# A change to a kernel

A Trainium2 kernel in Tile for eight cores. Each change is traced through the code before it is run; then its result is given, and at the end why.

## The reference

~~~python
import jax, jax.numpy as jnp
from jax import lax
import numpy as np
D_MODEL = 1024
BATCH = 1
SEQ = 512
DEPTH = 2
MEM_LEN = 256
HEAD_DIM = 64
N_SB_HEADS = 8
N_FOX_HEADS = 8
N_MEM_HEADS = 4
MEM_HEAD_DIM = 128
SB_W = N_SB_HEADS * HEAD_DIM
FOX_W = N_FOX_HEADS * HEAD_DIM
MEM_W = N_MEM_HEADS * MEM_HEAD_DIM
N_BRANCH = 3
IN_W = 3 * SB_W + 3 * FOX_W + N_FOX_HEADS + MEM_W
D_FF = ((8 * D_MODEL // 3 + 127) // 128) * 128
Q_BLOCK = 128
RMS_EPS = 1e-6
kernel_name = 'hybrid_sb_fox_mem_macaron'
def _rmsnorm(t, g):
    t32 = t.astype(jnp.float32)
    t32 = t32 * lax.rsqrt(jnp.mean(t32 * t32, axis=-1, keepdims=True) + RMS_EPS)
    return t32.astype(t.dtype) * g
def _swiglu(t, w_gate, w_up, w_down):
    return (jax.nn.silu(t @ w_gate) * (t @ w_up)) @ w_down
def _split_heads(t, n_heads):
    b, s, _ = t.shape
    return t.reshape(b, s, n_heads, -1).transpose(0, 2, 1, 3)
def _merge_heads(t):
    b, h, s, d = t.shape
    return t.transpose(0, 2, 1, 3).reshape(b, s, h * d)
def _query_blocks(t):
    b, h, s = t.shape[:3]
    t = t.reshape((b, h, s // Q_BLOCK, Q_BLOCK) + t.shape[3:])
    return jnp.moveaxis(t, 2, 0)
def _unblock(o):
    nb, b, h, blk, d = o.shape
    return jnp.moveaxis(o, 0, 2).reshape(b, h, nb * blk, d)
def _stick_breaking_attention(q, k, v):
    b, h, s_len, d = q.shape
    scale = d ** -0.5
    key_pos = jnp.arange(s_len)
    def block(args):
        qb, i = args
        z = jnp.einsum('bhqd,bhkd->bhqk', qb, k).astype(jnp.float32) * scale
        q_pos = i * Q_BLOCK + jnp.arange(Q_BLOCK)
        mask = key_pos[None, :] < q_pos[:, None]
        log_beta = jax.nn.log_sigmoid(z)
        log_not = jnp.where(mask, log_beta - z, 0.0)
        log_between = lax.cumsum(log_not, axis=3, reverse=True) - log_not
        w = jnp.where(mask, jnp.exp(log_beta + log_between), 0.0)
        return jnp.einsum('bhqk,bhkd->bhqd', w.astype(v.dtype), v)
    out = lax.map(block, (_query_blocks(q), jnp.arange(s_len // Q_BLOCK)))
    return _unblock(out)
def _forgetting_attention(q, k, v, log_f):
    b, h, s_len, d = q.shape
    scale = d ** -0.5
    key_pos = jnp.arange(s_len)
    c = lax.cumsum(log_f.astype(jnp.float32), axis=2)
    neg = jnp.finfo(jnp.float32).min
    def block(args):
        qb, cb, i = args
        z = jnp.einsum('bhqd,bhkd->bhqk', qb, k).astype(jnp.float32) * scale
        z = z + cb[..., :, None] - c[..., None, :]
        q_pos = i * Q_BLOCK + jnp.arange(Q_BLOCK)
        mask = key_pos[None, :] <= q_pos[:, None]
        p = jax.nn.softmax(jnp.where(mask, z, neg), axis=-1)
        return jnp.einsum('bhqk,bhkd->bhqd', p.astype(v.dtype), v)
    out = lax.map(block, (_query_blocks(q), _query_blocks(c), jnp.arange(s_len // Q_BLOCK)))
    return _unblock(out)
def _memory_attention(q, k, v):
    z = jnp.einsum('bhqd,bhkd->bhqk', q, k).astype(jnp.float32) * (q.shape[-1] ** -0.5)
    p = jax.nn.softmax(z, axis=-1)
    return jnp.einsum('bhqk,bhkd->bhqd', p.astype(v.dtype), v)
def setup_float32(seed: int = 0) -> dict:
    key = jax.random.key(0)
    ks = jax.random.split(key, 32)
    L = DEPTH
    def w(k, shape, fan_in):
        return jax.random.normal(k, shape, jnp.float32) * (fan_in ** -0.5)
    def gain(k, shape):
        return 1.0 + 0.05 * jax.random.normal(k, shape, jnp.float32)
    return {
        'x': jax.random.normal(ks[0], (BATCH, SEQ, D_MODEL), jnp.float32),
        'mem': jax.random.normal(ks[1], (BATCH, MEM_LEN, D_MODEL), jnp.float32),
        'ffn1_pre_g': gain(ks[2], (L, D_MODEL)),
        'ffn1_post_g': gain(ks[3], (L, D_MODEL)),
        'ffn1_w_gate': w(ks[4], (L, D_MODEL, D_FF), D_MODEL),
        'ffn1_w_up': w(ks[5], (L, D_MODEL, D_FF), D_MODEL),
        'ffn1_w_down': w(ks[6], (L, D_FF, D_MODEL), D_FF),
        'mix_pre_g': gain(ks[7], (L, D_MODEL)),
        'mix_post_g': gain(ks[8], (L, D_MODEL)),
        'w_in': w(ks[9], (L, D_MODEL, IN_W), D_MODEL),
        'b_forget': 2.0 + 0.5 * jax.random.normal(ks[10], (L, N_FOX_HEADS), jnp.float32),
        'mem_norm_g': gain(ks[11], (D_MODEL,)),
        'w_mem_kv': w(ks[12], (L, D_MODEL, 2 * MEM_W), D_MODEL),
        'w_gate': w(ks[13], (L, D_MODEL, N_BRANCH * D_MODEL), D_MODEL),
        'b_gate': 0.02 * jax.random.normal(ks[14], (L, N_BRANCH * D_MODEL), jnp.float32),
        'w_br_sb': w(ks[15], (L, SB_W, D_MODEL), SB_W),
        'w_br_fox': w(ks[16], (L, FOX_W, D_MODEL), FOX_W),
        'w_br_mem': w(ks[17], (L, MEM_W, D_MODEL), MEM_W),
        'w_out': w(ks[18], (L, D_MODEL, D_MODEL), D_MODEL),
        'ffn2_pre_g': gain(ks[19], (L, D_MODEL)),
        'ffn2_post_g': gain(ks[20], (L, D_MODEL)),
        'ffn2_w_gate': w(ks[21], (L, D_MODEL, D_FF), D_MODEL),
        'ffn2_w_up': w(ks[22], (L, D_MODEL, D_FF), D_MODEL),
        'ffn2_w_down': w(ks[23], (L, D_FF, D_MODEL), D_FF),
    }
def reference_float32(x, mem, ffn1_pre_g, ffn1_post_g, ffn1_w_gate, ffn1_w_up, ffn1_w_down,
              mix_pre_g, mix_post_g, w_in, b_forget, mem_norm_g, w_mem_kv, w_gate, b_gate,
              w_br_sb, w_br_fox, w_br_mem, w_out,
              ffn2_pre_g, ffn2_post_g, ffn2_w_gate, ffn2_w_up, ffn2_w_down):
    mem_n = _rmsnorm(mem, mem_norm_g)
    split_at = np.cumsum([SB_W, SB_W, SB_W, FOX_W, FOX_W, FOX_W, N_FOX_HEADS])
    h = x
    for l in range(DEPTH):
        f = _swiglu(_rmsnorm(h, ffn1_pre_g[l]), ffn1_w_gate[l], ffn1_w_up[l], ffn1_w_down[l])
        h = h + 0.5 * _rmsnorm(f, ffn1_post_g[l])
        u = _rmsnorm(h, mix_pre_g[l])
        proj = u @ w_in[l]
        q_sb, k_sb, v_sb, q_fx, k_fx, v_fx, f_logit, q_mem = jnp.split(proj, split_at, axis=-1)
        o_sb = _stick_breaking_attention(_split_heads(q_sb, N_SB_HEADS), _split_heads(k_sb, N_SB_HEADS),
                                         _split_heads(v_sb, N_SB_HEADS))
        log_f = jax.nn.log_sigmoid((f_logit + b_forget[l]).astype(jnp.float32)).transpose(0, 2, 1)
        o_fx = _forgetting_attention(_split_heads(q_fx, N_FOX_HEADS), _split_heads(k_fx, N_FOX_HEADS),
                                     _split_heads(v_fx, N_FOX_HEADS), log_f)
        k_mem, v_mem = jnp.split(mem_n @ w_mem_kv[l], 2, axis=-1)
        o_mem = _memory_attention(_split_heads(q_mem, N_MEM_HEADS), _split_heads(k_mem, N_MEM_HEADS),
                                  _split_heads(v_mem, N_MEM_HEADS))
        g_sb, g_fx, g_mem = jnp.split(jax.nn.sigmoid(u @ w_gate[l] + b_gate[l]), N_BRANCH, axis=-1)
        merged = (g_sb * (_merge_heads(o_sb) @ w_br_sb[l])
                  + g_fx * (_merge_heads(o_fx) @ w_br_fox[l])
                  + g_mem * (_merge_heads(o_mem) @ w_br_mem[l]))
        h = h + _rmsnorm(merged @ w_out[l], mix_post_g[l])
        f = _swiglu(_rmsnorm(h, ffn2_pre_g[l]), ffn2_w_gate[l], ffn2_w_up[l], ffn2_w_down[l])
        h = h + 0.5 * _rmsnorm(f, ffn2_post_g[l])
    return h
_drawn_inputs = setup_float32
def setup_float32(seed=0):
    import zlib
    import numpy as np
    out = dict(_drawn_inputs(seed))
    spreads = {}
    factors = {'mem_norm_g': 5.854, 'b_gate': 7.169}
    for name, (base, spread) in spreads.items():
        noise = np.random.default_rng([zlib.crc32(name.encode()), seed]).standard_normal(out[name].shape)
        drawn = base * np.exp(spread * noise) if base else spread * noise
        out[name] = __import__('jax').numpy.asarray(drawn.astype(out[name].dtype))
    for name, factor in factors.items():
        out[name] = (out[name] * factor).astype(out[name].dtype)
    return out
def setup_inputs():
    return {k: jnp.asarray(v).astype(jnp.bfloat16) for k, v in setup_float32(0).items()}
def reference(**inputs):
    out = reference_float32(**{k: v.astype(jnp.float32) for k, v in inputs.items()})
    return jax.tree.map(lambda v: v.astype(jnp.bfloat16), out)
~~~

## The kernel

This version passes the check below. Parts that the changes do not touch are left out, as marked.

~~~python
# ... lines 1 to 3 stand in the diff
from concourse import mybir
AF = mybir.ActivationFunctionType
ALU = mybir.AluOpType
AX = mybir.AxisListType
BF = mybir.dt.bfloat16
F32 = mybir.dt.float32
ET = mybir.EngineType
GROUPS = [list(range(8))]
CORES = ("core_a", "core_b", "hbm")
HID = 352
HT = (128, 128, 96)
# ... lines 15 to 20 stand in the diff
    return {
        "ffn1_w_gate": col, "ffn1_w_up": col, "ffn1_w_down": row,
        "ffn2_w_gate": col, "ffn2_w_up": col, "ffn2_w_down": row,
# ... lines 24 to 26 left out
def _constants():
# ... lines 28 to 37 left out
    spread[:8] = (np.arange(8)[:, None] == (b // 16))
    packed = np.concatenate([ident, tri_incl, mask_fox, mask_sb, keep_sb, neg_tri, neg_one, spread], 1)
# ... lines 40 to 55 stand in the diff
        s.n, s.succ, s.done, s.path = len(self.steps), [], None, 0.0
        for d in s.deps:
# ... lines 58 to 122 stand in the diff
    packed, same = _constants()
    packed_d = nc.inline_tensor(packed, name="cpacked")
    same_d = nc.inline_tensor(same, name="csame")
    pid = nc.partition_id()
    plan = Planner(dict(ps=8, t512=8, F=4, uc=2, hid=4, G=4, oa=4, S=4, wt=4, PT=3, pn=3, pm=4))
    def PE(cols, fn, deps, **k):
        return plan.add("PE", cols * 0.00053 + 0.02, fn, deps, **k)
    def DV(dur, fn, deps, **k):
        return plan.add("DVE", dur, fn, deps, **k)
    def AC(dur, fn, deps, **k):
# ... lines 133 to 138 stand in the diff
        tc.sbuf_pool(name="act", bufs=4) as ap,
        tc.sbuf_pool(name="persist", bufs=1) as hp,
        tc.psum_pool(name="ps", bufs=8) as pp,
        tc.manual_schedule(engines={ET.PE, ET.DVE, ET.Activation, ET.Pool, ET.SP}),
    ):
        def ps(dt=F32):
            return pp.tile([128, 512 if dt == F32 else 1024], dt, name="ps", tag="ps")
        last_pe = [None]
        def mm(dst, lhsT, rhs, s, e):
            last_pe[0] = nc.tensor.matmul(dst, lhsT, rhs, start=s, stop=e)
        def transpose(dst, src):
            nc.tensor.transpose(dst, src, ident)
        nc.scalar.preload_act_table_set("natural_log_exp_and_others")
        XC = {0: ap.tile([128, 1024], BF, name="xc0", tag="t512", bufs=8)}
# ... lines 153 to 155 left out
        g0 = cp.tile([128, 1024], BF, name="g0")
        nc.scalar.dma_start(out=g0[:], in_=ins["ffn1_pre_g"][0:1, :].partition_broadcast(128).rearrange("p a b -> p (a b)"))
        G = cp.tile([128, 128], F32, name="G")
# ... lines 159 to 172 left out
        def small_loads():
# ... lines 174 to 178 left out
            for i, n in enumerate(gnames):
                nc.gpsimd.dma_start(out=graw[:, i, :, :], in_=ins[n].rearrange("l (q e) -> q l e", q=8))
            nc.gpsimd.dma_start(out=G[:], in_=same_d[:, :])
# ... lines 182 to 187 stand in the diff
            def fn():
                for dst, src in dmas():
                    d = nc.sync.dma_start(out=dst, in_=src)
                    if pace and last_pe[0] is not None:
                        tc.add_manual_dep(
                            d.ins, last_pe[0].ins.name,
                            mybir.DependencyInfo(mybir.DependencyClass.Sync, mybir.DependencyReason.DATA),
                            reason="pace the weight loads")
            s = plan.add("SP", max(0.6, dur * (2.0 if pace else 1.0)), fn, deps, lat=2.2, name=name, rank=rank)
# ... lines 197 to 204 stand in the diff
                t["u"] = wp.tile([128, 8 * HID + 32], BF, name=f"wu{l}{f}", tag="wu", bufs=2)
                t["d"] = wp.tile([128, 3, 1024], BF, name=f"wd{l}{f}", tag="wd", bufs=2)
                for x in "gu":
                    nc.gpsimd.memset(t[x][:, 8 * HID:], 0.0)
                W[l, f] = t
            a = PL(0.3, alloc, deps, lat=0.1)
# ... lines 211 to 226 stand in the diff
            t["qm"] = wqm = wp.tile([128, 8, 128], BF, name=f"wqm{l}")
            t["ga"] = wga = wp.tile([128, 8, 3, 128], BF, name=f"wga{l}")
            t["mk"] = wmk = wp.tile([128, 8, 192], BF, name=f"wmk{l}")
            t["br"] = wbr = wp.tile([128, 3, 4, 128], BF, name=f"wbr{l}")
            t["o"] = wo = wp.tile([128, 1024], BF, name=f"wo{l}")
            braw = wp.tile([128, 4], BF, name=f"braw{l}")
# ... lines 233 to 254 stand in the diff
                for rr in range(0, 8, 4):
                    r["br"].append(load(128 * 512, lambda b=b, n=n, rr=rr: [
# ... lines 257 to 259 left out
        memraw = wp.tile([128, 2, 1024], BF, name="memraw")
        mg = wp.tile([128, 1024], BF, name="mg")
        gains = cp.tile([128, 6, 2, 128], BF, name="gains")
        def gain(i):
            pt = ps()
# ... lines 265 to 267 left out
        H = [hp.tile([128, 128], F32, name=f"H{c}") for c in range(NC)]
        MH = [hp.tile([128, 1], F32, name=f"MH{c}") for c in range(NC)]
        U = [hp.tile([128, 8, 8, 16], BF, name=f"U{c}") for c in range(NC)]
# ... lines 271 to 277 stand in the diff
            cell = {}
            def ld():
                if c:
                    XC[c] = ap.tile([128, 1024], BF, name=f"xc{c}", tag="t512", bufs=8)
                    nc.sync.dma_start(out=XC[c][:], in_=ins["x"][0, c * 128:(c + 1) * 128, :])
            d = [plan.add("SP", 0.8, ld, (), lat=2.0, acq="t512", rank=(250.0, 150.0, 140.0)[c - 1]) if c else PL(0.01, ld, (), lat=3.4, acq="t512")]
            def sq():
                cell["j"] = ap.tile([128, 1024], BF, name="fj", tag="F")
                cell["st"] = ap.tile([128, 3], F32, name="st0", bufs=12)
                nc.scalar.activation(cell["j"][:], XC[c][:], AF.Square, accum_out=cell["st"][:, 0:1])
                act_ln(cell["st"][:, 1:2], cell["st"][:, 0:1], bias=eps[:], scale=1.0 / 1024)
                nc.scalar.activation(cell["st"][:, 2:3], cell["st"][:, 1:2], AF.Exp, scale=-0.5)
            s = AC(1.4, sq, d, acq="F", rel="F")
# ... lines 291 to 298 stand in the diff
                if h == 0:
# ... lines 300 to 316 stand in the diff
            h = PL(0.4, lambda: nc.gpsimd.tensor_copy(H[c][:], XR[:, c, :]), [small], rank=-20)
            def sq():
                cell["j"] = ap.tile([128, 128], F32, name="junk")
                cell["st"] = ap.tile([128, 1], F32, name="sti", bufs=12)
                nc.vector.scalar_tensor_tensor(cell["j"][:], XR[:, c, :], 1.0, XR[:, c, :], op0=ALU.mult, op1=ALU.mult, accum_out=cell["st"][:])
            s = DV(0.25, sq, [small], rank=-20)
            def g():
                cell["p"] = ps()
                mm(cell["p"][:, 0:1], G[:], cell["st"][:], True, True)
            m = PE(128, g, [s], acq=1, rank=-20)
            e = DV(0.1, lambda: nc.vector.tensor_copy(MH[c][:], cell["p"][:, 0:1]), [m], rel=1, rank=-20)
            return [h, e]
        holder = {}
        first_sems = [16]
        def exchange(c, F, deps, post, pre):
            cell = holder[c] = {}
            third = post[0] == 1
            def rs():
                with tc.collective(replica_groups=GROUPS, shared_outs=[FR[c][:], U[c][:]] + ([OA[c][:]] if third else []), shared_ins=[F()[:]], sems=first_sems.pop() if first_sems else 3 if third else 2, stream=f"s{c}") as cc:
                    cell["cc"] = cc
                    r = cc.sems[-1]
                    inc = cc.remote_dma_broadcast_einops(
                        FR[c][:], F()[:], remote_sem=r,
                        reduce="R (S i) (j e) -> S (j i) e", sizes=dict(i=16, j=8), op=ALU.add)
                    cc.wait_inc(r, inc, acquire=[FR[c][:]], acquire_for_writing=[F()[:]])
            s = PL(0.8, rs, deps, lat=4.3, rel="F")
# ... lines 343 to 356 stand in the diff
                n = 3
                def hw():
                    nc.vector.scalar_tensor_tensor(cell["j"][:], H[c][:], 2.0, cell["w"][:], op0=ALU.mult, op1=ALU.mult, accum_out=cell["st"][:, 1:2])
# ... lines 360 to 366 stand in the diff
            sg = PE(256, g, last, acq=1)
            def r1():
# ... lines 369 to 371 left out
            if pre is not None:
# ... lines 373 to 382 left out
                sh = DV(0.22, lambda: nc.vector.scalar_tensor_tensor(
                    H[c][:], cell["w"][:], cell["r"][:, 1:2], H[c][:], op0=ALU.mult, op1=ALU.add), [s1, sm])
                def r2():
                    act_ln(cell["r"][:, 2:3], MH[c][:], bias=eps[:])
                    nc.scalar.activation(cell["r"][:, 3:4], cell["r"][:, 2:3], AF.Exp, scale=-0.5)
# ... lines 388 to 403 stand in the diff
                        U[c][:].rearrange("p r k i -> p r (k i)"), cell["us"][:], remote_sem=cc.sems[-2], repeat="R p f -> S p R f")
                    cc.wait_inc(cc.sems[-2], inc, acquire=[U[c][:]], acquire_for_writing=[cell["us"][:]])
# ... lines 406 to 410 left out
            sh = DV(0.22, hb, [s1])
            full = U[c][:].rearrange("p r k i -> p (r k i)")
            def ag():
# ... lines 414 to 417 left out
                cc.wait_inc(cc.sems[-2], inc, acquire=[U[c][:]], acquire_for_writing=[cell["hb"][:]])
            sa = PL(0.2, ag, [sh], lat=2.6)
# ... lines 420 to 480 stand in the diff
                cell = {}
                def sq(t=t, cell=cell):
                    j = ap.tile([128, 1024], BF, name="fj", tag="F")
                    st = cell["st"] = ap.tile([128, 3], F32, name="st0", bufs=12)
# ... lines 485 to 491 stand in the diff
                    if t == 0:
                        mtc["mt"] = cp.tile([128, 8, 256], BF, name="mt", tag="gm")
                    cell["p"] = ps(BF)
                    for k in range(8):
                        transpose(cell["p"][:, k * 128:(k + 1) * 128], memraw[:, t, k * 128:(k + 1) * 128])
                p = PE(1024, tr, [s] + gdep + ev, acq=1)
                def e(h, t=t, cell=cell):
# ... lines 499 to 505 stand in the diff
                wmk = W[l]["mk"]
                cell = {}
# ... lines 508 to 515 left out
                def e1(l=l, cell=cell):
                    nc.vector.tensor_copy(KM[l][:], cell["p"][:, 0:256])
                    nc.vector.tensor_copy(VM[l][:].rearrange("p t c -> p (t c)"), cell["p"][:, 256:384])
# ... lines 519 to 532 left out
        def mixer(c, l, udep, memdep):
            cell = {"nmm": 1}
            t = W[l]
            wl = WL[l]
            cols = slice(c * 128, c * 128 + 128)
            nk = (c + 1) * 128
# ... lines 539 to 548 left out
                nc.scalar.mul(QF[l][0:64, cols], cell["pq"][64:128, 0:128], 0.125)
            def ev3():
# ... lines 551 to 557 stand in the diff
                cell["uc"] = ap.tile([128, 8, 8, 16], BF, name="uc", bufs=2)
                nc.vector.tensor_copy(cell["uc"][:], U[c][:].rearrange("p r k i -> p k r i"))
            s = DV(0.35, ucopy, udep, acq="uc")
            def pv():
                cell["pv"] = ps()
                for k in range(8):
                    mm(cell["pv"][:, 0:129], cell["uc"][:, k, :, :].rearrange("p r i -> p (r i)"), t["v"][:, k, 0:129], k == 0, k == 7)
            p = PE(1040, pv, [s] + wl["v"], acq=1, rel="uc")
            def f1():
                cell["fl"] = ap.tile([128, 4], F32, name="fl", bufs=12)
                nc.scalar.activation(cell["fl"][:, 0:1], cell["pv"][:, 128:129], AF.Exp, scale=-1.0, bias=t["nb"][:, 0:1])
            s = AC(0.2, f1, [p] + wl["nb"])
            def f2():
                a = cell["fl"]
                nc.vector.tensor_scalar(a[:, 0:1], a[:, 0:1], 1e18, None, op0=ALU.min)
                nc.vector.tensor_scalar(a[:, 1:2], cell["pv"][:, 128:129], -1.0, t["nb"][:, 0:1], op0=ALU.mult, op1=ALU.add)
            s2 = DV(0.2, f2, [s])
            sv = DV(0.2, lambda: nc.vector.tensor_copy(V[l][:, c, :], cell["pv"][:, 0:128]), [p, s2], rel=1)
# ... lines 576 to 603 left out
                cell["pm"] = ps()
# ... lines 605 to 607 left out
            def evm():
                cell["qm"] = ap.tile([128, 128], BF, name="qm", bufs=6)
# ... lines 610 to 630 left out
            def z2():
                z = cell["z2"] = ps()
                S = cell["S"]
# ... lines 634 to 644 left out
            def softmax(key, n, scale, p, tag):
                st = {}
                def m1():
                    st["t"] = ap.tile([128, 4], F32, name="smt", bufs=12)
# ... lines 649 to 651 left out
                def m2():
                    st["e"] = ap.tile([128, 512], F32, name="pe", tag="t512", bufs=8)
                    nc.scalar.activation(st["e"][:, 0:n], cell[key][:, 0:n], AF.Exp, bias=st["t"][:, 1:2], scale=scale, accum_out=st["t"][:, 2:3])
                s = AC(0.15 + n * 0.00085, m2, [s], rel=1, acq="t512")
                def m3():
                    nc.vector.reciprocal(st["t"][:, 3:4], st["t"][:, 2:3])
                    cell[key + "p"] = ap.tile([128, 512 if tag == "pn" else 256], BF, name=tag, bufs=3 if tag == "pn" else 4)
# ... lines 659 to 665 left out
            sfx = softmax("zf", nk, 1.0, p, "pn")
            def zm():
                cell["zm"] = ps()
                mm(cell["zm"][:, 0:256], cell["qm"][:], KM[l][:], True, True)
            p = PE(256, zm, [sqm] + memdep, acq=1)
# ... lines 671 to 686 stand in the diff
                    mm(po[0:64, 0:128], V[l][:, kb, 0:64], cell["wt"][:, kb * 128:(kb + 1) * 128], kb == 0, kb == c)
                for kb in range(c + 1):
# ... lines 689 to 711 left out
            sg = []
# ... lines 713 to 742 left out
            ev = two_banks(c, cell, lambda h: [(cell["acc"][:], t["o"][:, h * 512:(h + 1) * 512])], [s] + wl["o"])
            return (lambda: cell["F"]), ev
        load_ffn(0, 1, pace=False)
        gdep = []
        gpe = {}
        for i in range(6):
            def gm(i=i):
                gpe[i] = ps()
                mm(gpe[i][:, 0:256], spread[0:8, :], graw[:, i, :, :].rearrange("p l e -> p (l e)"), True, True)
            p = PE(256, gm, [small], acq=1, rank=-20)
# ... lines 753 to 771 stand in the diff
            if l == 0:
# ... lines 773 to 783 stand in the diff
            if l == 0:
                load_ffn(1, 2, deps=done)
        total = plan.run()
        print("planned", total)
~~~

## The check

Each version is built for the chip and then run in the instruction-level simulator with its race detector on. The run must end, and the outputs must be finite and agree with the reference within bounds. A version can fail by a data race, a semaphore race, a deadlock, NaN or inf, wrong values, a read of memory that it has not written, or a refusal by the build. The simulator fills memory that was never written with NaN and refuses most reads of bytes that still belong to an earlier tile. Tile gives a tile its slot at its first write; tiles of one tag take their slots in the order in which the code first writes them, while other ready work may be reordered; a deadlock over slots is found when the kernel is built.

## Change 1, to the kernel above

~~~diff
--- before.py
+++ after.py
@@ -1,3 +1,5 @@
+import heapq
+import random
 import ml_dtypes
 import numpy as np
 import concourse.bass as bass
@@ -15,6 +17,7 @@
 NEG = -1.0e30
 NC = 4
 SKEW = 5.0
+TRIALS = 1
 def input_shard_spec():
     col = (None, None, CORES)
     row = (None, CORES, None)
@@ -40,16 +43,16 @@
     same = (a % 16 == b % 16).astype(np.float32) / 1024.0
     return packed.astype(ml_dtypes.bfloat16), same.astype(np.float32)
 class Step:
-    __slots__ = ("eng", "dur", "fn", "deps", "acq", "rel", "lat", "succ", "path", "n", "done", "name", "rank", "pri")
+    __slots__ = ("eng", "dur", "fn", "deps", "acq", "rel", "lat", "succ", "path", "n", "done", "name", "rank", "stage")
 class Planner:
     def __init__(self, limits):
         self.steps = []
         self.limits = dict(limits)
-        self.bonus = 0.0
+        self.stage = ("all", None)
     def add(self, eng, dur, fn, deps=(), acq=0, rel=0, lat=0.2, name="", rank=0.0):
         s = Step()
         s.eng, s.dur, s.fn, s.lat, s.name, s.rank = eng, dur, fn, lat, name, rank
-        s.pri = self.bonus
+        s.stage = self.stage
         s.acq = {"ps": acq} if isinstance(acq, int) and acq else dict.fromkeys(acq.split(), 1) if acq else {}
         s.rel = {"ps": rel} if isinstance(rel, int) and rel else dict.fromkeys(rel.split(), 1) if rel else {}
         s.deps = [d for d in deps if d is not None]
@@ -58,65 +61,100 @@
             d.succ.append(s)
         self.steps.append(s)
         return s
+    def simulate(self, pri):
+        order = []
+        left = [len(s.deps) for s in self.steps]
+        at = [0.0] * len(self.steps)
+        ready = {}
+        for s in self.steps:
+            if not s.deps:
+                ready.setdefault(s.eng, []).append(s)
+        free = {}
+        have = dict(self.limits)
+        events = [0.0]
+        t = 0.0
+        rels = []
+        end_all = 0.0
+        while len(order) < len(self.steps):
+            t = heapq.heappop(events)
+            while events and events[0] <= t + 1e-9:
+                t = heapq.heappop(events)
+            while rels and rels[0][0] <= t + 1e-9:
+                for k in heapq.heappop(rels)[2].items():
+                    have[k[0]] += k[1]
+            for eng in sorted(ready):
+                if eng == "NONE":
+                    for s in list(ready[eng]):
+                        if at[s.n] <= t + 1e-9:
+                            ready[eng].remove(s)
+                            order.append((t, s))
+                            for k, v in s.rel.items():
+                                have[k] += v
+                    continue
+                if free.get(eng, 0.0) > t + 1e-9:
+                    continue
+                best = None
+                for s in ready[eng]:
+                    if at[s.n] <= t + 1e-9 and (best is None or pri[s.n] > pri[best.n]):
+                        if all(have[k] >= v for k, v in s.acq.items()):
+                            best = s
+                if best is None:
+                    continue
+                s = best
+                ready[eng].remove(s)
+                order.append((t, s))
+                for k, v in s.acq.items():
+                    have[k] -= v
+                end = t + s.dur
+                free[eng] = end
+                heapq.heappush(events, end)
+                if s.rel:
+                    when = end + (s.lat if eng == "POOL" else 0.15)
+                    heapq.heappush(rels, (when, s.n, s.rel))
+                    heapq.heappush(events, when)
+                done = end + s.lat
+                end_all = max(end_all, done)
+                for x in s.succ:
+                    left[x.n] -= 1
+                    at[x.n] = max(at[x.n], done)
+                    if not left[x.n]:
+                        ready.setdefault(x.eng, []).append(x)
+                        heapq.heappush(events, at[x.n])
+            if not events:
+                return 1e9, order
+        return end_all, order
     def run(self):
         for s in reversed(self.steps):
             s.path = s.dur + s.lat + max((x.path for x in s.succ), default=0.0)
-        for s in self.steps:
-            s.pri += s.path + s.rank
-        left = {s.n: len(s.deps) for s in self.steps}
-        at = {}
-        waiting = {}
-        ready = {s.n: 0.0 for s in self.steps if not s.deps}
-        free = {}
-        rels = []
-        t, have = 0.0, dict(self.limits)
-        remaining = len(self.steps)
-        while remaining:
-            for when, n in [x for x in rels if x[0] <= t + 1e-9]:
-                for k, v in n.items():
-                    have[k] += v
-                rels.remove((when, n))
-            picked = True
-            while picked:
-                picked = False
-                by_eng = {}
-                for n, when in ready.items():
-                    s = self.steps[n]
-                    if when <= t + 1e-9 and free.get(s.eng, 0.0) <= t + 1e-9:
-                        if any(have[k] < v for k, v in s.acq.items()):
-                            continue
-                        b = by_eng.get(s.eng)
-                        if b is None or (s.pri, -s.n) > (b.pri, -b.n):
-                            by_eng[s.eng] = s
-                for s in sorted(by_eng.values(), key=lambda s: -s.pri):
-                    if any(have[k] < v for k, v in s.acq.items()):
-                        continue
-                    picked = True
-                    remaining -= 1
-                    del ready[s.n]
-                    for k, v in s.acq.items():
-                        have[k] -= v
-                    s.fn()
-                    end = t + s.dur
-                    free[s.eng] = end
-                    if s.rel:
-                        rels.append((end + (s.lat if s.eng == "POOL" else 0.15), s.rel))
-                    s.done = end + s.lat
-                    for x in s.succ:
-                        left[x.n] -= 1
-                        at[x.n] = max(at.get(x.n, 0.0), s.done)
-                        if not left[x.n]:
-                            ready[x.n] = at[x.n]
-            nxt = [w for w in ready.values() if w > t + 1e-9]
-            nxt += [w for w in free.values() if w > t + 1e-9]
-            nxt += [w for w, _ in rels if w > t + 1e-9]
-            if remaining:
-                t = min(nxt)
+        base = [s.path + s.rank for s in self.steps]
+        rng = random.Random(1)
+        stages = sorted({s.stage for s in self.steps})
+        best = None
+        cur = {}
+        for k in stages:
+            cur[k] = SKEW * (NC - 1 - k[1]) if k[1] is not None else 0.0
+        noise = [0.0] * len(self.steps)
+        for trial in range(TRIALS):
+            c, nz = dict(cur), noise
+            if trial:
+                if rng.random() < 0.5:
+                    for k in rng.sample(stages, 3):
+                        c[k] += rng.gauss(0, 4.0)
+                else:
+                    nz = list(noise)
+                    for _ in range(25):
+                        nz[rng.randrange(len(nz))] += rng.gauss(0, 6.0)
+            total, order = self.simulate([base[s.n] + c[s.stage] + nz[s.n] for s in self.steps])
+            if best is None or total <= best[0]:
+                best = (total, order)
+                cur, noise = c, nz
+        for t, s in best[1]:
+            s.fn()
         busy = {}
         for s in self.steps:
             busy[s.eng] = busy.get(s.eng, 0) + s.dur
         print("busy", busy, "path", max(s.path for s in self.steps))
-        return t
+        return best[0]
 def kernel(tc, ins, outs):
     nc = tc.nc
     out = outs[0]
@@ -133,6 +171,8 @@
         return plan.add("ACT", dur, fn, deps, **k)
     def PL(dur, fn, deps, **k):
         return plan.add("POOL", dur, fn, deps, **k)
+    def FREE(rel, deps):
+        plan.add("NONE", 0.0, lambda: None, deps, rel=rel, lat=0.0)
     with (
         tc.sbuf_pool(name="const", bufs=1) as cp,
         tc.sbuf_pool(name="wts", bufs=1) as wp,
@@ -182,6 +222,10 @@
             nc.gpsimd.dma_start(out=cst[:, 128:], in_=packed_d[:, 128:])
         small = PL(8.0, small_loads, (), lat=2.0, rank=-50)
         W, WL = {}, {}
+        def rows(w):
+            return w.rearrange("(a m x) c -> a x m c", a=4, x=32)
+        def quarters(tile, src):
+            return [(tile[32 * h:32 * h + 32], src[h]) for h in range(4)]
         last_load = [None]
         def load(nbytes, dmas, deps=(), pace=True, short=False, name="", rank=0.0):
             dur = nbytes / 330e3 * (2 if short else 1)
@@ -197,8 +241,8 @@
             return s
         def load_ffn(l, f, deps=(), pace=True):
             t = {}
-            gs = ins[f"ffn{f}_w_gate"][l].rearrange("(k p) c -> p k c", p=128)
-            us = ins[f"ffn{f}_w_up"][l].rearrange("(k p) c -> p k c", p=128)
+            gs = rows(ins[f"ffn{f}_w_gate"][l])
+            us = rows(ins[f"ffn{f}_w_up"][l])
             ds_ = ins[f"ffn{f}_w_down"][l]
             def alloc():
                 t["g"] = wp.tile([128, 8 * HID + 32], BF, name=f"wg{l}{f}", tag="wg", bufs=2)
@@ -211,16 +255,15 @@
             res = {}
             for x, src in (("g", gs), ("u", us)):
                 res[x] = []
-                n = 2 if pace else 4
-                for h in range(0, 8, n):
-                    res[x].append(load(128 * n * HID * 2, lambda x=x, src=src, h=h: [
-                        (t[x][:, h * HID:(h + n) * HID].rearrange("p (k c) -> p k c", k=n), src[:, h:h + n, :])],
+                for h in range(4):
+                    res[x].append(load(32 * 8 * HID * 2, lambda x=x, src=src, h=h: [
+                        (t[x][32 * h:32 * h + 32, 0:8 * HID].rearrange("p (k c) -> p k c", k=8), src[h])],
                         deps=[a], pace=pace, rank=0.0 if pace else 300.0 if x == "g" else 200.0))
             res["d"] = [load(HT[m] * 2048, lambda m=m: [(t["d"][0:HT[m], m, :], ds_[m * 128:m * 128 + HT[m], :])], deps=[a], pace=pace)
                         for m in range(3)]
             WL[l, f] = res
         def load_mix(l):
-            win = ins["w_in"][l].rearrange("(k p) c -> p k c", p=128)
+            win = rows(ins["w_in"][l])
             t = W[l] = {}
             t["qk"] = wqk = wp.tile([128, 8, 4, 64], BF, name=f"wqk{l}")
             t["v"] = wv = wp.tile([128, 8, 130], BF, name=f"wv{l}")
@@ -233,22 +276,23 @@
             t["nb"] = nb = wp.tile([128, 4], F32, name=f"nb{l}")
             B = 128 * 2 * 8
             r = WL[l] = {}
-            r["qk"] = [load(B * 64, lambda i=i, off=off: [(wqk[:, :, i, :], win[:, :, bass.ds(pid * 64 + off, 64)])], short=True)
+            r["qk"] = [load(B * 64, lambda i=i, off=off: quarters(wqk[:, :, i, :], win[:, :, :, bass.ds(pid * 64 + off, 64)]), short=True)
                        for i, off in enumerate((0, 1536, 512, 2048))]
-            r["v"] = [load(B * 64, lambda: [(wv[:, :, 0:64], win[:, :, bass.ds(pid * 64 + 1024, 64)])], short=True),
-                      load(B * 64, lambda: [(wv[:, :, 64:128], win[:, :, bass.ds(pid * 64 + 2560, 64)])], short=True),
-                      load(B * 32, lambda: [(wv[:, :, 128:129], win[:, :, bass.ds(pid + 3072, 1)])])]
+            r["v"] = [load(B * 64, lambda: quarters(wv[:, :, 0:64], win[:, :, :, bass.ds(pid * 64 + 1024, 64)]), short=True),
+                      load(B * 64, lambda: quarters(wv[:, :, 64:128], win[:, :, :, bass.ds(pid * 64 + 2560, 64)]), short=True),
+                      load(B * 32, lambda: quarters(wv[:, :, 128:129], win[:, :, :, bass.ds(pid + 3072, 1)]))]
             bb = [load(2000, lambda b=b: [(braw[:, 1 + b:2 + b], ins["b_gate"][l, bass.ds(pid * 128 + b * 1024, 128)].unsqueeze(1))])
                   for b in range(3)]
             bb.append(load(2000, lambda: [(braw[:, 0:1], ins["b_forget"][l:l + 1, bass.ds(pid, 1)].partition_broadcast(128).rearrange("p a b -> p (a b)"))]))
             r["nb"] = [PL(0.2, lambda: nc.gpsimd.tensor_scalar(nb[:], braw[:], -1.0, None, op0=ALU.mult), bb)]
-            r["qm"] = [load(B * 128, lambda: [(wqm[:], win[:, :, bass.ds((pid // 2) * 128 + 3080, 128)])], short=True)]
-            gs = ins["w_gate"][l].rearrange("(k p) c -> p k c", p=128)
-            r["ga"] = [load(B * 128, lambda b=b: [(wga[:, :, b, :], gs[:, :, bass.ds(pid * 128 + b * 1024, 128)])], short=True)
-                       for b in range(3)]
+            r["qm"] = [load(B * 64, lambda h=h: quarters(wqm[:], win[:, :, :, bass.ds((pid // 2) * 128 + 3080, 128)])[2 * h:2 * h + 2], short=True)
+                       for h in range(2)]
+            gs = rows(ins["w_gate"][l])
+            r["ga"] = [load(B * 64, lambda b=b, h=h: quarters(wga[:, :, b, :], gs[:, :, :, bass.ds(pid * 128 + b * 1024, 128)])[2 * h:2 * h + 2], short=True)
+                       for b in range(3) for h in range(2)]
             r["ga"].append(r["nb"][0])
             ms = ins["w_mem_kv"][l].rearrange("(k p) c -> p k c", p=128)
-            r["mk"] = [load(B * 128, lambda: [(wmk[:, :, 0:128], ms[:, :, bass.ds((pid // 2) * 128, 128)])], short=True),
+            r["mk"] = [*[load(B * 64, lambda h=h: [(wmk[:, 4 * h:4 * h + 4, 0:128], ms[:, 4 * h:4 * h + 4, bass.ds((pid // 2) * 128, 128)])], short=True) for h in range(2)],
                        load(B * 64, lambda: [(wmk[:, :, 128:192], ms[:, :, bass.ds(pid * 64 + 512, 64)])], short=True)]
             r["br"] = []
             for b, n in enumerate(("w_br_sb", "w_br_fox", "w_br_mem")):
@@ -271,7 +315,7 @@
         FR = [hp.tile([128, 128], BF, name=f"FR{c}") for c in range(NC)]
         OA = [hp.tile([128, 4, 3, 128], BF, name=f"OA{c}") for c in range(NC)]
         def uk(c, k):
-            return U[c][:, :, k, :]
+            return U[c][:, :, (k % 4) * 2 + k // 4, :]
         def act_ln(dst, src, **k):
             nc.scalar.activation(dst, src, AF.Ln, **k)
         def first_norm(c):
@@ -291,8 +335,12 @@
             def sc(h):
                 if h == 0:
                     cell["u"] = ap.tile([128, 1024], BF, name="u0", tag="uc", bufs=2)
-                q = slice(h * 512, h * 512 + 512)
-                nc.vector.scalar_tensor_tensor(cell["u"][:, q], XC[c][:, q], cell["st"][:, 2:3], g0[:, q], op0=ALU.mult, op1=ALU.mult)
+                for a in (2 * h, 2 * h + 1):
+                    q = slice(a * 256, a * 256 + 256)
+                    nc.vector.scalar_tensor_tensor(
+                        cell["u"][:].rearrange("p (m a x) -> p m a x", a=4, x=32)[:, :, a, :],
+                        XC[c][:, q].rearrange("p (m x) -> p m x", x=32), cell["st"][:, 2:3],
+                        g0[:, q].rearrange("p (m x) -> p m x", x=32), op0=ALU.mult, op1=ALU.mult)
             a = DV(0.65, lambda: sc(0), [s], acq="uc")
             b = DV(0.65, lambda: sc(1), [s, a], rel="t512")
             def tr(h):
@@ -300,17 +348,18 @@
                     cell["p"] = ps(BF)
                 for k in range(4 * h, 4 * h + 4):
                     transpose(cell["p"][:, k * 128:(k + 1) * 128], cell["u"][:, k * 128:(k + 1) * 128])
-            ta = PE(512, lambda: tr(0), [a], acq=1)
+            ta = PE(512, lambda: tr(0), [a, b], acq=1)
             tb = PE(512, lambda: tr(1), [b, ta], rel="uc")
             def ev(h):
-                dst = U[c][:].rearrange("p r k i -> p k r i")[:, 4 * h:4 * h + 4]
+                dst = U[c][:].rearrange("p r (b f) i -> p f b r i", f=2)[:, h]
                 src = cell["p"][:, h * 512:(h + 1) * 512].rearrange("p (k r i) -> p k r i", k=4, r=8)
                 if h:
                     nc.vector.tensor_copy(dst, src)
                 else:
                     nc.scalar.copy(dst, src)
             ea = AC(0.5, lambda: ev(0), [ta, tb])
-            eb = DV(0.6, lambda: ev(1), [tb, ea], rel=1)
+            eb = DV(0.4, lambda: ev(1), [tb])
+            FREE("ps", [ea, eb])
             return [ea, eb]
         def shard_init(c):
             cell = {}
@@ -343,14 +392,14 @@
             f = FR[c]
             def w():
                 cell["w"] = ap.tile([128, 128], F32, name="w")
-                cell["st"] = ap.tile([128, 3], F32, name="st", bufs=12)
                 cell["j"] = ap.tile([128, 128], F32, name="junk")
                 nc.vector.tensor_tensor(cell["w"][:], f[:], gains[:, post[0], post[1], :], op=ALU.mult)
             sw = DV(0.2, w, [s] + gdep)
             def f2():
+                cell["st"] = ap.tile([128, 3], F32, name="st", bufs=12)
                 j = ap.tile([128, 128], F32, name="junka")
                 nc.scalar.activation(j[:], f[:], AF.Square, accum_out=cell["st"][:, 0:1])
-            sf2 = AC(0.3, f2, [s, sw] if False else [s, sw])
+            sf2 = AC(0.3, f2, [s])
             last = [sf2]
             n = 1
             if pre is not None:
@@ -360,7 +409,7 @@
                 def w2():
                     j = ap.tile([128, 128], F32, name="junka")
                     nc.scalar.activation(j[:], cell["w"][:], AF.Square, accum_out=cell["st"][:, 2:3])
-                last += [DV(0.22, hw, [sw]), AC(0.3, w2, [sw])]
+                last += [DV(0.22, hw, [sw, sf2]), AC(0.3, w2, [sw, sf2])]
             def g():
                 cell["p"] = ps()
                 mm(cell["p"][:, 0:n], G[:], cell["st"][:, 0:n], True, True)
@@ -388,16 +437,10 @@
                 s2 = AC(0.4, r2, [sm])
                 def us():
                     cell["u"] = ap.tile([128, 128], BF, name="u", bufs=6)
+                    cell["us"] = ap.tile([128, 128], BF, name="us", bufs=6)
                     nc.vector.scalar_tensor_tensor(cell["u"][:], H[c][:], cell["r"][:, 3:4], gains[:, pre[0], pre[1], :], op0=ALU.mult, op1=ALU.mult)
-                su = DV(0.22, us, [sh, s2])
-                def tr():
-                    cell["pt"] = ps(BF)
-                    transpose(cell["pt"][:, 0:128], cell["u"][:])
-                st = PE(128, tr, [su], acq=1)
-                def ev():
-                    cell["us"] = ap.tile([128, 128], BF, name="us", bufs=6)
-                    nc.vector.tensor_copy(cell["us"][:], cell["pt"][:, 0:128])
-                se = DV(0.2, ev, [st], rel=1)
+                    nc.vector.transpose(cell["us"][:], cell["u"][:])
+                se = DV(0.45, us, [sh, s2])
                 def ag():
                     cc = cell["cc"]
                     inc = cc.remote_dma_broadcast_einops(
@@ -420,61 +463,67 @@
             return [plan.add("SP", 0.6, lambda: nc.sync.dma_start(out=out[0, c * 128:(c + 1) * 128, :], in_=full), [sa], lat=2.0)]
         def two_banks(c, cell, lhs_rhs, deps, key="F"):
             ev = []
+            last_m = None
             for h in range(2):
                 def m(h=h):
+                    if not h:
+                        cell["F"] = ap.tile([128, 1024], BF, name="F")
                     cell[f"pf{h}"] = pt = ps()
                     todo = lhs_rhs(h)
                     for i, (a, b) in enumerate(todo):
                         mm(pt[:], a, b, i == 0, i == len(todo) - 1)
-                p = PE(512 * cell["nmm"], m, deps, acq=1, rel="hid" if cell["nmm"] == 3 and h else "")
+                p = last_m = PE(512 * cell["nmm"], m, deps + [last_m], acq="ps" if h else "ps F", rel="hid" if cell["nmm"] == 3 and h else "")
                 def e(h=h):
-                    if "F" not in cell:
-                        cell["F"] = ap.tile([128, 1024], BF, name="F")
                     d = cell["F"][:, h * 512:(h + 1) * 512]
                     if h:
                         nc.scalar.copy(d, cell[f"pf{h}"][:])
                     else:
                         nc.vector.tensor_copy(d, cell[f"pf{h}"][:])
-                ev.append((AC if h else DV)(0.5 if h else 0.6, e, [p] + ev, rel=1, acq="" if h else "F"))
+                ev.append((AC if h else DV)(0.5 if h else 0.6, e, [p], rel=1))
             return ev
         def ffn(c, l, f, udep):
             cell = {"nmm": 3}
             wl = WL[l, f]
-            def proj(kind, m):
-                if m == 0:
-                    cell[kind] = ps()
+            def proj(kind, m, bank, col):
+                if col == 0:
+                    cell[bank] = ps()
                 w = W[l, f][kind]
                 for k in range(8):
-                    mm(cell[kind][:, m * 128:(m + 1) * 128], w[:, k * HID + m * 128:k * HID + (m + 1) * 128], uk(c, k), k == 0, k == 7)
+                    mm(cell[bank][:, col:col + 128], w[:, k * HID + m * 128:k * HID + (m + 1) * 128], uk(c, k), k == 0, k == 7)
             sg = []
-            for kind in "gu":
-                for m in range(3):
-                    sg.append(PE(1024, lambda kind=kind, m=m: proj(kind, m), udep + wl[kind] + sg[-1:], acq=1 if m == 0 else 0))
-            def e1():
-                cell["e"] = ap.tile([128, 384], F32, name="e", tag="t512", bufs=8)
-                nc.scalar.activation(cell["e"][:], cell["g"][:, 0:384], AF.Exp, scale=-1.0)
-            s = AC(0.4, e1, [sg[2]], acq="t512")
-            s = DV(0.25, lambda: nc.vector.tensor_scalar(cell["e"][:], cell["e"][:], 1e18, None, op0=ALU.min), [s])
-            def e2():
-                act_ln(cell["e"][:], cell["e"][:], bias=1.0)
-                nc.scalar.activation(cell["e"][:], cell["e"][:], AF.Exp, scale=-1.0)
-            s = AC(0.8, e2, [s])
-            def e3():
-                nc.vector.tensor_tensor(cell["e"][:], cell["e"][:], cell["g"][:, 0:384], op=ALU.mult)
-            s = DV(0.45, e3, [s], rel=1)
-            def e4():
-                cell["h"] = ap.tile([128, 384], BF, name="hid")
-                nc.vector.tensor_tensor(cell["h"][:], cell["e"][:], cell["u"][:, 0:384], op=ALU.mult)
-            s = DV(0.45, e4, [s, sg[5]], rel="ps t512", acq="hid")
+            for kind, m, bank, col in (("g", 0, "A", 0), ("g", 1, "A", 128), ("g", 2, "B", 0), ("u", 2, "B", 128), ("u", 0, "C", 0), ("u", 1, "C", 128)):
+                sg.append(PE(1024, lambda kind=kind, m=m, bank=bank, col=col: proj(kind, m, bank, col),
+                             udep + wl[kind] + sg[-1:], acq="" if col else "ps hid" if bank == "A" else "ps"))
+            def silu(bank, n, dep, up, updep, m0):
+                def e1():
+                    if bank == "A":
+                        cell["h"] = ap.tile([128, 384], BF, name="hid")
+                    cell["e" + bank] = ap.tile([128, 512], F32, name="e", tag="t512", bufs=8)
+                    nc.scalar.activation(cell["e" + bank][:, 0:n], cell[bank][:, 0:n], AF.Exp, scale=-1.0)
+                s = AC(0.06 + n * 0.00085, e1, [dep], acq="t512")
+                s = DV(0.06 + n * 0.00055, lambda: nc.vector.tensor_scalar(cell["e" + bank][:, 0:n], cell["e" + bank][:, 0:n], 1e18, None, op0=ALU.min), [s])
+                def e2():
+                    e = cell["e" + bank][:, 0:n]
+                    act_ln(e, e, bias=1.0)
+                    nc.scalar.activation(e, e, AF.Exp, scale=-1.0)
+                s = AC(0.12 + n * 0.0017, e2, [s])
+                def e3():
+                    e = cell["e" + bank][:, 0:n]
+                    nc.vector.tensor_tensor(e, e, cell[bank][:, 0:n], op=ALU.mult)
+                s = DV(0.06 + n * 0.00105, e3, [s], rel="ps" if bank == "A" else "")
+                def e4():
+                    nc.vector.tensor_tensor(cell["h"][:, m0:m0 + n], cell["e" + bank][:, 0:n], cell[up][:, 256 - n if bank == "B" else 0:256], op=ALU.mult)
+                return DV(0.06 + n * 0.00105, e4, [s, updep], rel="ps t512")
+            hs = [silu("A", 256, sg[1], "C", sg[5], 0), silu("B", 128, sg[3], "B", sg[3], 256)]
             ev = two_banks(c, cell, lambda h: [(cell["h"][0:HT[m], m * 128:(m + 1) * 128],
                                                 W[l, f]["d"][0:HT[m], m, h * 512:(h + 1) * 512]) for m in range(3)],
-                           [s] + wl["d"])
+                           hs + wl["d"])
             return (lambda: cell["F"]), ev
         KM = [wp.tile([128, 256], BF, name=f"km{l}") for l in range(2)]
         VM = [wp.tile([128, 2, 64], BF, name=f"vm{l}") for l in range(2)]
         mtc = {}
         def mem_setup():
-            d1 = load(128 * 4096, lambda: [(memraw[:], ins["mem"][0].rearrange("(t p) d -> p t d", p=128))])
+            d1 = [load(128 * 2048, lambda t=t: [(memraw[:, t, :], ins["mem"][0, t * 128:(t + 1) * 128, :])]) for t in range(2)]
             d2 = load(128 * 2048, lambda: [(mg[:], ins["mem_norm_g"][:].unsqueeze(0).partition_broadcast(128).rearrange("p a b -> p (a b)"))])
             ev = []
             for t in range(2):
@@ -485,7 +534,7 @@
                     nc.scalar.activation(j[:], memraw[:, t, :], AF.Square, accum_out=st[:, 0:1])
                     act_ln(st[:, 1:2], st[:, 0:1], bias=eps[:], scale=1.0 / 1024)
                     nc.scalar.activation(st[:, 2:3], st[:, 1:2], AF.Exp, scale=-0.5)
-                s = AC(1.4, sq, [d1], acq="F", rel="F")
+                s = AC(1.4, sq, [d1[t]], acq="F", rel="F")
                 s = DV(1.2, lambda t=t, cell=cell: nc.vector.scalar_tensor_tensor(
                     memraw[:, t, :], memraw[:, t, :], cell["st"][:, 2:3], mg[:], op0=ALU.mult, op1=ALU.mult), [s, d2])
                 def tr(t=t, cell=cell):
@@ -499,7 +548,8 @@
                     (nc.scalar.copy if h else nc.vector.tensor_copy)(
                         mtc["mt"][:, 4 * h:4 * h + 4, t * 128:(t + 1) * 128], cell["p"][:, h * 512:(h + 1) * 512].rearrange("p (k c) -> p k c", k=4))
                 a = DV(0.6, lambda e=e: e(0), [p])
-                b = AC(0.5, lambda e=e: e(1), [p, a], rel=1)
+                b = AC(0.5, lambda e=e: e(1), [p])
+                FREE("ps", [a, b])
                 ev += [a, b]
             res = []
             for l in range(2):
@@ -551,7 +601,8 @@
                 nc.vector.tensor_copy(KF[l][0:64, cols], cell["pq"][64:128, 128:256])
             a1 = DV(0.2, ev1, [p])
             a2 = AC(0.4, ev2, [p])
-            a3 = DV(0.2, ev3, [p, a1, a2], rel=1)
+            a3 = DV(0.2, ev3, [p])
+            FREE("ps", [a1, a2, a3])
             sbk = [a1, a2, prev.get(("ks", l))]
             prev["ks", l] = a2
             def ucopy():
@@ -671,16 +722,17 @@
             smm = softmax("zm", 256, 128.0 ** -0.5, p, "pm")
             def tr():
                 cell["pt"] = ps(BF)
+                cell["PT"] = ap.tile([128, 768], BF, name="PT", bufs=3)
                 for kb in range(c + 1):
                     transpose(cell["pt"][:, kb * 128:(kb + 1) * 128], cell["zfp"][:, kb * 128:(kb + 1) * 128])
                 for kb in range(2):
                     transpose(cell["pt"][:, nk + kb * 128:nk + (kb + 1) * 128], cell["zmp"][:, kb * 128:(kb + 1) * 128])
-            p = PE(nk + 256, tr, [sfx, smm], acq=1, rel="pn pm")
+            p = PE(nk + 256, tr, [sfx, smm], acq="ps PT", rel="pn pm")
             def evt():
-                cell["PT"] = ap.tile([128, 768], BF, name="PT", bufs=3)
                 nc.vector.tensor_copy(cell["PT"][:, 0:nk], cell["pt"][:, 0:nk])
-            e1 = DV(0.06 + nk * 0.00105, evt, [p], acq="PT")
-            e2 = AC(0.3, lambda: nc.scalar.copy(cell["PT"][:, nk:nk + 256], cell["pt"][:, nk:nk + 256]), [p, e1], rel=1)
+            e1 = DV(0.06 + nk * 0.00105, evt, [p])
+            e2 = AC(0.3, lambda: nc.scalar.copy(cell["PT"][:, nk:nk + 256], cell["pt"][:, nk:nk + 256]), [p])
+            FREE("ps", [e1, e2])
             def av1():
                 cell["po"] = po = ps()
                 for kb in range(c + 1):
@@ -753,19 +805,19 @@
             gdep.append(DV(0.35, lambda i=i: nc.vector.tensor_scalar(
                 gains[:, i, :, :].rearrange("p l e -> p (l e)"), gpe[i][:, 0:256],
                 0.5 if i in (1, 5) else 1.0, None, op0=ALU.mult), [p], rel=1, rank=-20))
-        def each():
+        def each(name):
             for c in range(NC):
-                plan.bonus = SKEW * (NC - 1 - c)
+                plan.stage = (name, c)
                 yield c
-            plan.bonus = 0.0
-        ud = [first_norm(c) for c in each()]
-        hd = [shard_init(c) for c in each()]
+            plan.stage = ("all", None)
+        ud = [first_norm(c) for c in each("n")]
+        hd = [shard_init(c) for c in each("i")]
         load_mix(0)
         load_ffn(0, 2)
         md = None
         for l in range(2):
             done = []
-            for c in each():
+            for c in each(f"f1{l}"):
                 F, ev = ffn(c, l, 1, ud[c])
                 done += ev
                 ud[c] = exchange(c, F, ev + (hd[c] if l == 0 else []), (1, l), (2, l))
@@ -773,11 +825,11 @@
                 load_ffn(1, 1, deps=done)
                 load_mix(1)
                 md = mem_setup()
-            for c in each():
+            for c in each(f"m{l}"):
                 F, ev = mixer(c, l, ud[c], md[l])
                 ud[c] = exchange(c, F, ev, (3, l), (4, l))
             done = []
-            for c in each():
+            for c in each(f"f2{l}"):
                 F, ev = ffn(c, l, 2, ud[c])
                 done += ev
                 ud[c] = exchange(c, F, ev, (5, l), (0, l + 1) if l == 0 else None)
~~~

### Trace

1. The hunks in order:
   - Imports, `TRIALS = 1`, `Planner`: `simulate(pri)` computes an order first and the `fn`s run afterwards. `stage` replaces `bonus`, and `FREE` adds zero-length "NONE" steps.
   - `rows`/`quarters`: new row order for the ffn gate/up weights and for `wqk`, `wv`, `wqm`, `wga`. `mk` and mem loads are split.
   - `uk`: index into `U[c]` becomes `(k % 4) * 2 + k // 4`.
   - `first_norm`: permuted write of `u0`, new `ev` destination in `U`, and `FREE("ps", ...)`.
   - `exchange`: `st` moves to `f2`. The PE transpose and its PSUM copy become `nc.vector.transpose`.
   - `two_banks`: the F tile call and acquire move to the matmul step.
   - `ffn`: banks A/B/C and two `silu` chains.
   - `mem_setup` and mixer: copies lose mutual deps, and `PT` is acquired at the transpose.
   - `each(name)`: stages.

2. Weight order. `w.rearrange("(a m x) c -> a x m c", a=4, x=32)` makes the row 256a + 32m + x, with m in 0..7. `quarters` puts `src[h]` at partitions 32h..32h+31, so `tile[32a + x, m]` = row 256a + 32m + x. First: partition 0, k=0 holds row 0. Middle: partition 37, k=3 holds 256 + 96 + 5 = 357. Last: partition 127, k=7 holds 768 + 224 + 31 = 1023. Shapes are [32, 8, cols] on both sides. The loads cover all four quarters; `qm` and `ga` take two quarters in each of two steps.

3. Does `first_norm` give matching rows? `u0` position 128m + 32a + x receives `XC` column 256a + 32m + x, with the same slice of `g0`. After the 128-wide transpose of block k, partition 32a + x holds feature 256a + 32k + x, which matches step 2. `sc(0)` writes only a=0,1, so every block also needs `sc(1)`; `ta` now waits `[a, b]`. The order closes.

4. Where does block k land in `U`? `rearrange("p r (b f) i -> p f b r i", f=2)[:, h]` selects slot 2b + h, and the source block is k = 4h + b. The slot is therefore 2(k % 4) + k // 4: k=0→0, k=1→2, k=3→6, k=4→1, k=7→7. `uk` computes the same number. Consumers that go through `uk` are consistent.

5. Does the exchange path fill the same slots? The reduce-scatter `"R (S i) (j e) -> S (j i) e"` gives `H` partition 16j + i and column e, feature 128j + e. The Trainium skill's VectorE page says the DVE transpose of 128x128 is a grid of independently transposed 32x32 blocks. Input partition 32A + 16f + i (j = 2A + f) and column 32B + y therefore go to partition 32A + y and column 32B + 16f + i. That column is slot 2B + f with token i. The feature is 256A + 128f + 32B + y, so a = A, m = 4f + B and x = y. Slot 2(m % 4) + m // 4 = 2B + f. It agrees with `uk`, so replacing the full transpose is correct here. Operands are bf16 SBUF tiles of 128x128, and both start at partition 0.

6. Which printed readers of `U` bypass `uk`? The mixer has `nc.vector.tensor_copy(cell["uc"][:], U[c][:].rearrange("p r k i -> p k r i"))`. No hunk alters it. `uc[:, s]` is then slot s, not k-block s. The consumer is `mm(cell["pv"][:, 0:129], cell["uc"][:, k, :, :]..., t["v"][:, k, 0:129], k == 0, k == 7)`, also unaltered.

7. Does `t["v"]` follow slot order instead? Its loads are `quarters(wv[:, :, 0:64], win[:, :, :, ...])`, so by step 2 its index is m. Slot s holds m = 4(s % 2) + s // 2: s=0→0, 1→4, 2→1, 3→5, 4→2, 5→6, 6→3, 7→7. At k=1, `uc` supplies features 256a + 128 + x (m=4) while `wv` supplies rows 256a + 32 + x. At k=3 it is m=5 against m=3. Only k=0 and k=7 match, so six of eight contraction blocks pair unrelated features and weights.
   The previous kernel used one identity order in both, so the pairing became wrong through this change.

8. Reach of the mispairing. `pv` columns 0:128 become `V[l][:, c, :]`, the values of both the stick-breaking and the forgetting heads. Column 128 is the forget logit, which passes through `f1`/`f2`. All values stay finite: the mispaired dot products have about the size of the true ones. About three quarters of each dot product is random with respect to the true one, so V is nearly uncorrelated with the reference. It enters two of the three gated branches in both layers, and the branch sum is then rms-normalised and added to h at full scale. That is far above a rounding-level bound.

9. Can something stop the run earlier? FFN slots: A, B and C acquire three `ps`; releases are `e3` of A, `e4` of A and `e4` of B, three in all. `hid` is acquired at A and released on the second `two_banks` matmul; `t512` is two acquired, two released. Columns: A and C are used 0:256; B has gate at 0:128 and up at 128:256, read as `256 - n` = 128. `hid` is written 0:256 and 256:384. The last weight read ends at 7·352 + 384 = 2848 = 8·352 + 32, inside the zeroed tail. Four chunks holding A and B would fill eight banks, but `e3` of A and `e4` of B release theirs without waiting for C. No stop shows.

10. Is a PSUM race opened where copies lost mutual deps, e.g. `ea` on ACT and `eb` on DVE reading one bank? The PSUM page warns that two engines on one bank collide. Tile tracks same-bank pairs and orders them within a tensor, so dropping the planner dep removes only a planning constraint. `FREE` releases after both, at their completion. This closes.

11. `st` in `exchange` is now created by `sf2`, and its other writers `hw` and `w2` depend on `sf2`. With `pre` None, `sg` no longer waits for `sw`, so a function using `cell["w"]` could in principle be emitted before `w`. `sw` is ready as early as `sf2`, while the later one needs ACT, PE and further steps first; some of those lines are left out. It is a thin possibility only. In `ffn`, `e4` of B uses `cell["h"]` made in `e1` of A, whose matmuls finish two steps earlier.

12. F slots: the tile call moves to the matmul, but the first write stays in `e`, with one acquire per chunk and the release at the collective. `PT` is likewise created earlier and first written by `evt` or the ACT copy. No cycle follows from the printed lines.

13. Weighing: the permutation is consistent for every `uk` reader, but the V and forget projection pairs slot order with block order. That occurs on every schedule and gives finite, wrong numbers. The build-order doubt of step 11 is slight. The forecast is a run to the end with outputs outside the bounds.

Verdict before the run: it gives wrong values (chance of passing: 4 in 100).

### Result

The version gave wrong values.

~~~text
AssertionError: relative error 2.784137e-01 > 2e-2
assert 0.27841365966453974 < 0.02
~~~

## Trying a fix

Steps 6 and 7 found it: relative error 0.278 against 2e-2 is finite and wrong, as six of the eight `pv` products pair slot `k` of `uc` with block `k` of `t["v"]`. The repair must pick slot `(k % 4) * 2 + k // 4`, as `uk` does; `pv` is the only printed reader of `uc`.

~~~diff
--- before.py
+++ after.py
@@ -613,5 +613,5 @@
                 cell["pv"] = ps()
                 for k in range(8):
-                    mm(cell["pv"][:, 0:129], cell["uc"][:, k, :, :].rearrange("p r i -> p (r i)"), t["v"][:, k, 0:129], k == 0, k == 7)
+                    mm(cell["pv"][:, 0:129], cell["uc"][:, (k % 4) * 2 + k // 4, :, :].rearrange("p r i -> p (r i)"), t["v"][:, k, 0:129], k == 0, k == 7)
             p = PE(1040, pv, [s] + wl["v"], acq=1, rel="uc")
             def f1():
~~~

Block k of `wv` now meets the slot that holds features 256a + 32k + x, for all eight k, so V and the forget logit are again full dot products. Tiles, counts and order of steps stay as they were, so no new wait or slot is involved. The remaining risk is a reader of `U` in left-out lines that bypasses `uk`. It looks unlikely. Chance of passing: 91 in 100.

The patched version passed the check.

The pass confirms that the slot order in `pv` accounts for the wrong values, and that no reader of `U` in the left-out lines breaks this check; that no such reader bypasses `uk` is not shown. The patch cures the fault, adds no order and gives up nothing of the change. The hunks passed together, none was tested alone, and the patched version was not run on a chip. Reordering the blocks in `ucopy` would be another place to mend.

## Why change 1 failed

The deciding rule comes from the code: both operands of an accumulated contraction must name the same features in the same order. Before the change `uk` returned slot k and `win` used `"(k p) c -> p k c"`, so `ucopy`, which bypasses `uk`, needed no renumbering. The Trainium skill's TensorE page says a matmul computes lhsT.T @ rhs, so a chip would compute the same wrong sums (not run).

The trace in hindsight. The verdict before the run was right. Steps 6 and 7 decided it: the unchanged `ucopy` against the reordered `wv`, with the slot list and the two matches k=0 and k=7 correct.

Step 8 is false in "V is nearly uncorrelated with the reference": two of eight blocks still match, so the expected correlation is about 0.25.

The pass of the patched version settles, for this check, the doubts of steps 9, 10, 11 and 12, whose lines it leaves as they were. Step 11 rested partly on left-out lines. Step 11's thin planning doubt still stands in the patched version's code, without showing as a failure.

To carry over. When a change permutes the blocks of a shared activation and its weights behind an index helper, check each reader that takes the buffer directly, and list the block that each slot holds against the weight block multiplied with it.
